# A change to a kernel

A Trainium2 kernel in Tile. Each change is traced through the code before it is run; then its result is given, and at the end why.

## The inputs

From the reference program:

~~~python
D_MODEL = 2048
BATCH = 1
SEQ = 256
DEPTH = 1
D_MIX = D_MODEL
HEAD_DIM = 128
N_Q_HEADS = 8
N_KV_HEADS = 2
GROUP = N_Q_HEADS // N_KV_HEADS
ATTN_W = N_Q_HEADS * HEAD_DIM
LRU_W = D_MIX - ATTN_W
LRU_BLOCKS = 8
LRU_BW = LRU_W // LRU_BLOCKS
LRU_C = 8.0
CONV_W = 4
CONV_LEFT = 2
D_FF = 5632
PLE_DIM = 256
GRID_W = 64
ROPE_THETA = 10000.0
AXIS_DIM = HEAD_DIM // 2
Q_BLOCK = 128
EPS = 1e-6
IN_COLS = ATTN_W + 2 * N_KV_HEADS * HEAD_DIM + 2 * LRU_W
kernel_name = "hymba_style_bidir_attn_rglru_macaron_layer"
_drawn_inputs = setup_inputs
def setup_inputs(seed: int = 0) -> dict:
    key = jax.random.key(seed)
    ks = jax.random.split(key, 32)
    f32 = jnp.float32
    def w(k, shape, fan_in, gain=1.0):
        return jax.random.normal(k, shape, f32) * (gain * fan_in ** -0.5)
    def gain(k, shape):
        return jnp.ones(shape, f32) + 0.01 * jax.random.normal(k, shape, f32)
    a0 = jax.random.uniform(ks[20], (DEPTH, 2, LRU_W), f32, 0.9, 0.999)
    sg = a0 ** (1.0 / LRU_C)
    lam = jnp.log(sg) - jnp.log1p(-sg)
    return {
        "x": jax.random.normal(ks[0], (BATCH, SEQ, D_MODEL), f32),
        "p": jax.random.normal(ks[1], (DEPTH, BATCH, SEQ, PLE_DIM), f32),
        "norm_ffn1": gain(ks[2], (DEPTH, D_MODEL)),
        "w1_ffn1": w(ks[3], (DEPTH, D_MODEL, D_FF), D_MODEL),
        "w3_ffn1": w(ks[4], (DEPTH, D_MODEL, D_FF), D_MODEL),
        "w2_ffn1": w(ks[5], (DEPTH, D_FF, D_MODEL), D_FF),
        "norm_mix": gain(ks[6], (DEPTH, D_MODEL)),
        "w_in": w(ks[7], (DEPTH, D_MODEL, IN_COLS), D_MODEL),
        "q_norm": gain(ks[8], (DEPTH, HEAD_DIM)),
        "k_norm": gain(ks[9], (DEPTH, HEAD_DIM)),
        "conv_w": w(ks[10], (DEPTH, CONV_W, LRU_W), CONV_W),
        "conv_b": 0.01 * jax.random.normal(ks[11], (DEPTH, LRU_W), f32),
        "lru_wa": w(ks[12], (DEPTH, 2, LRU_BLOCKS, LRU_BW, LRU_BW), LRU_BW),
        "lru_ba": 0.01 * jax.random.normal(ks[13], (DEPTH, 2, LRU_BLOCKS, LRU_BW), f32),
        "lru_wi": w(ks[14], (DEPTH, 2, LRU_BLOCKS, LRU_BW, LRU_BW), LRU_BW),
        "lru_bi": 0.01 * jax.random.normal(ks[15], (DEPTH, 2, LRU_BLOCKS, LRU_BW), f32),
        "lru_lambda": lam,
        "w_out": w(ks[16], (DEPTH, D_MIX, D_MODEL), D_MIX),
        "norm_ffn2": gain(ks[17], (DEPTH, D_MODEL)),
        "w1_ffn2": w(ks[18], (DEPTH, D_MODEL, D_FF), D_MODEL),
        "w3_ffn2": w(ks[19], (DEPTH, D_MODEL, D_FF), D_MODEL),
        "w2_ffn2": w(ks[21], (DEPTH, D_FF, D_MODEL), D_FF),
        "norm_ple": gain(ks[22], (DEPTH, D_MODEL)),
        "w_ple_gate": w(ks[23], (DEPTH, D_MODEL, D_MODEL), D_MODEL),
        "w_ple_proj": w(ks[24], (DEPTH, PLE_DIM, D_MODEL), PLE_DIM),
        "norm_final": gain(ks[25], (D_MODEL,)),
    }
def setup_inputs(seed=0):
    import zlib
    import numpy as np
    out = dict(_drawn_inputs(seed))
    spreads = {}
    factors = {'norm_ffn1': 8.0,
     'norm_mix': 8.0,
     'q_norm': 35.146,
     'k_norm': 35.557,
     'lru_ba': 64.0,
     'lru_bi': 49.407,
     'norm_ffn2': 200.0,
     'norm_ple': 200.0,
     'norm_final': 161.505,
     'p': 29.903,
     'conv_b': 8.0,
     'w_ple_gate': 46.456,
     'w_ple_proj': 29.737}
    for name, (base, spread) in spreads.items():
        noise = np.random.default_rng([zlib.crc32(name.encode()), seed]).standard_normal(out[name].shape)
        drawn = base * np.exp(spread * noise) if base else spread * noise
        out[name] = __import__('jax').numpy.asarray(drawn.astype(out[name].dtype))
    for name, factor in factors.items():
        out[name] = (out[name] * factor).astype(out[name].dtype)
    return out
~~~

## The kernel

This version passes the check below.

~~~python
import math
from contextlib import contextmanager
import numpy as np
import concourse.bass as bass
import concourse.tile as tile
from concourse import mybir
from concourse.masks import make_identity
from concourse._compat import with_exitstack
F32 = mybir.dt.float32
F32R = mybir.dt.float32r
AF = mybir.ActivationFunctionType
ALU = mybir.AluOpType
AX = mybir.AxisListType
PSUM = bass.MemoryType.PSUM
P = 128
D = 2048
S = 256
NH = S // P
FF = 5632
C = 512
NKD = D // P
NFC = FF // C
EPS = 1e-6
HD = 128
GRID_W = 64
THETA = 10000.0
O_G1, O_GM, O_G2, O_GP = 0, 16, 32, 48
O_BA, O_BI, O_LAM, O_CW, O_CB = 64, 80, 96, 112, 144
N_PAR = 152
@with_exitstack
def hymba_layer(ctx, tc, xT, x, pT, w1a, w3a, w2a, win, lruw, wout, w1b, w3b, w2b,
                wgate, wple, par, qkg, rope, gfin, out):
    nc = tc.nc
    const = ctx.enter_context(tc.tile_pool(name="const", bufs=1))
    wraw = ctx.enter_context(tc.tile_pool(name="wraw", bufs=3))
    wspl = ctx.enter_context(tc.tile_pool(name="wspl", bufs=4))
    act = ctx.enter_context(tc.tile_pool(name="act", bufs=4))
    mid = ctx.enter_context(tc.tile_pool(name="mid", bufs=19))
    tok = ctx.enter_context(tc.tile_pool(name="tok", bufs=7))
    sml = ctx.enter_context(tc.tile_pool(name="sml", bufs=4))
    acc = ctx.enter_context(tc.tile_pool(name="acc", bufs=5, space=PSUM))
    trp = ctx.enter_context(tc.tile_pool(name="trp", bufs=3, space=PSUM))
    def f32(ap):
        return ap.bitcast(F32)
    def flat(ap):
        return ap.rearrange("p a b -> p (a b)")
    def split(src, hi, lo):
        nc.scalar.copy(hi, src)
        nc.vector.tensor_tensor(lo, src, f32(hi), op=ALU.subtract)
    def split_gain(src, gain, hi, lo):
        nc.scalar.activation(hi, src, AF.Copy, scale=gain)
        nc.vector.scalar_tensor_tensor(lo, src, gain, f32(hi), op0=ALU.mult, op1=ALU.subtract)
    def wtiles(src, nk, step=4):
        step = min(step, nk)
        raw = wraw.tile([P, 4, C], F32, tag="raw", name="raw")
        for j in range(0, nk, step):
            nc.sync.dma_start(raw[:, j:j + step, :], src[:, j * C:(j + step) * C].rearrange(
                "p (k n) -> p k n", n=C))
        got = []
        for j in range(0, nk, 2):
            hi = wspl.tile([P, 2, C], F32R, tag="whi", name="whi")
            lo = wspl.tile([P, 2, C], F32R, tag="wlo", name="wlo")
            for i in range(0, 2, min(step, 2)):
                e = i + min(step, 2)
                split(raw[:, j + i:j + e, :], hi[:, i:e, :], lo[:, i:e, :])
            got += [(hi[:, 0, :], lo[:, 0, :]), (hi[:, 1, :], lo[:, 1, :])]
        return got
    @contextmanager
    def later(n):
        at = tc.cur_priority
        tc.cur_priority = at + n
        yield
        tc.cur_priority = at
    def mm3(ps, ah, al, wh, wl, first, last):
        nc.tensor.matmul(ps, lhsT=ah, rhs=wh, start=first, stop=False)
        nc.tensor.matmul(ps, lhsT=ah, rhs=wl, start=False, stop=False)
        nc.tensor.matmul(ps, lhsT=al, rhs=wh, start=False, stop=last)
    def proj(aT, srcs, nk=4, steps=(4, 4, 4, 4)):
        ps = [acc.tile([P, C], F32, tag="acc", name="acc") for _ in range(NH)]
        n = len(srcs)
        for g in range(n):
            if callable(aT[g]):
                aT[g] = aT[g]()
            hi, lo = aT[g]
            ws = wtiles(srcs[g], nk, steps[g % 4])
            for k in range(nk):
                for h in range(NH):
                    cols = slice(h * P, (h + 1) * P)
                    mm3(ps[h], hi[:, k, cols], lo[:, k, cols], *ws[k],
                        first=(g == 0 and k == 0), last=(g == n - 1 and k == nk - 1))
        return ps
    def act_pair(pool, tag):
        return (pool.tile([P, 4, S], F32R, tag=f"{tag}", name=f"{tag}_hi"),
                pool.tile([P, 4, S], F32R, tag=f"{tag}", name=f"{tag}_lo"))
    def act_pair2(tag):
        return (act.tile([P, 4, S], F32R, tag=f"{tag}_hi", name=f"{tag}_hi"),
                act.tile([P, 4, S], F32R, tag=f"{tag}_lo", name=f"{tag}_lo"))
    par_sb = const.tile([P, N_PAR], F32, name="par_sb")
    def first_act(g):
        def make():
            xr = mid.tile([P, 4, S], F32, tag="mid", name="xr")
            step = 2 if g == 0 else 4
            hi, lo = act_pair2("aT")
            for k in range(0, 4, step):
                nc.sync.dma_start(flat(xr[:, k:k + step, :]), xT[g, :, k * S:(k + step) * S])
                if g == 0 and k == 0:
                    nc.sync.dma_start(par_sb, par)
            for k in range(4):
                split_gain(xr[:, k, :], par_sb[:, O_G1 + 4 * g + k:O_G1 + 4 * g + k + 1],
                           hi[:, k, :], lo[:, k, :])
            return hi, lo
        return make
    a1 = [first_act(g) for g in range(4)]
    x_sb = const.tile([P, NH, D], F32, name="x_sb")
    ident = const.tile([P, P], F32, name="ident")
    make_identity(nc, ident)
    mhalf = const.tile([P, 8], F32, name="mhalf")
    nc.gpsimd.memset(mhalf, -0.5)
    def rsqrt(dst, ssum, n, width):
        v = sml.tile([P, 8], F32, tag="rs_v", name="rs_v")[:, :width]
        nc.vector.tensor_scalar(v, ssum, 1.0 / n, EPS, op0=ALU.mult, op1=ALU.add)
        nc.gpsimd.tensor_tensor(dst, v, mhalf[:, :width], op=ALU.pow)
    def square_sum(dst, src):
        junk = tok.tile([P, C], F32, tag="tok", name="junk")
        nc.scalar.activation(junk, src, AF.Square, accum_out=dst)
    def new_ssq():
        return sml.tile([P, NH, 4], F32, tag="ssq", name="ssq", bufs=2)
    def inv_rms(ssq):
        s = sml.tile([P, NH], F32, tag="ssum", name="ssum", bufs=2)
        nc.vector.reduce_sum(s, ssq, axis=AX.X)
        r = sml.tile([P, NH], F32, tag="inv", name="inv", bufs=2)
        rsqrt(r, s, D, NH)
        return r
    def transpose_into(blocks, evac):
        for b in range(2):
            ps = trp.tile([P, 2, S], F32, tag="tr", name="tr")
            for j in range(2):
                for h in range(NH):
                    nc.tensor.transpose(ps[:, j, h * P:(h + 1) * P],
                                        blocks[h][:, (2 * b + j) * P:(2 * b + j + 1) * P], ident)
            evac(b, ps)
    def residual(ps, n, scale):
        for h in range(NH):
            xs = x_sb[:, h, n * C:(n + 1) * C]
            nc.vector.scalar_tensor_tensor(xs, ps[h], scale, xs, op0=ALU.mult, op1=ALU.add)
    def next_act(n, gain_at, ssq):
        hi, lo = act_pair2("aT")
        def evac(b, ps):
            for j in range(2):
                k = 2 * b + j
                at = gain_at + 4 * n + k
                split_gain(ps[:, j, :], par_sb[:, at:at + 1], hi[:, k, :], lo[:, k, :])
        blocks = [x_sb[:, h, n * C:(n + 1) * C] for h in range(NH)]
        transpose_into(blocks, evac)
        for h in range(NH):
            square_sum(ssq[:, h, n:n + 1], blocks[h])
        return hi, lo
    def ffn(aT, norm, w1, w3, w2, gain_at, steps):
        r = None
        for part, (c0, c1) in enumerate(((0, 6), (6, NFC))):
            hT = []
            for c in range(c0, c1):
                pg = proj(aT, [w1[c, g] for g in range(4)], steps=steps if c == 0 else (4, 4, 4, 4))
                if r is None:
                    r = norm()
                sg = []
                for h in range(NH):
                    s = tok.tile([P, C], F32, tag="tok", name="sg")
                    nc.scalar.activation(s, pg[h], AF.Silu, scale=r[:, h:h + 1])
                    sg.append(s)
                pu = proj(aT, [w3[c, g] for g in range(4)])
                hs = []
                for h in range(NH):
                    t = tok.tile([P, C], F32, tag="tok", name="hs")
                    nc.vector.scalar_tensor_tensor(t, pu[h], r[:, h:h + 1], sg[h],
                                                   op0=ALU.mult, op1=ALU.mult)
                    hs.append(t)
                hi, lo = act_pair(mid, "mid")
                transpose_into(hs, lambda b, ps: split(
                    ps, hi[:, 2 * b:2 * b + 2, :], lo[:, 2 * b:2 * b + 2, :]))
                hT.append((hi, lo))
            done = part == 1
            nxt = []
            ssq = new_ssq() if done else None
            for n in range(4):
                ps = proj(hT, [w2[n, g] for g in range(c0, c1)])
                residual(ps, n, 0.5)
                if done:
                    nxt.append(next_act(n, gain_at, ssq))
        return nxt, inv_rms(ssq)
    def first_norm():
        for h in range(NH):
            nc.sync.dma_start(x_sb[:, h, :], x[h * P:(h + 1) * P, :])
        ssq = new_ssq()
        for h in range(NH):
            for n in range(4):
                square_sum(ssq[:, h, n:n + 1], x_sb[:, h, n * C:(n + 1) * C])
        return inv_rms(ssq)
    am, rm = ffn(a1, first_norm, w1a, w3a, w2a, O_GM, (1, 2, 4, 4))
    early = tc.cur_priority
    tc.cur_priority = early - 2000
    qkg_sb = tok.tile([P, C], F32, tag="tok", name="qkg_sb").rearrange("p (a d) -> p a d", d=HD)
    nc.sync.dma_start(qkg_sb, qkg.rearrange("p (a d) -> p a d", d=HD))
    rope_sb = tok.tile([P, C], F32, tag="tok", name="rope_sb")
    nc.sync.dma_start(rope_sb, rope)
    rope_sb = rope_sb.rearrange("p (a h d) -> p a h d", a=2, d=HD)
    tabs = const.tile([P, 2, 2, NH, HD], F32, name="tabs")
    for m in range(2):
        for t in range(2):
            for h in range(NH):
                nc.vector.tensor_mul(tabs[:, m, t, h, :], rope_sb[:, t, h, :], qkg_sb[:, 2 * m + t, :])
    cneg = const.tile([P, 16], F32, name="cneg")
    lam = par_sb[:, O_LAM:O_LAM + 16]
    t0 = sml.tile([P, 16], F32, tag="l0", name="l0", bufs=1)
    t1 = sml.tile([P, 16], F32, tag="l1", name="l1", bufs=1)
    t2 = sml.tile([P, 16], F32, tag="l2", name="l2", bufs=1)
    neg = sml.tile([P, 16], F32, tag="l3", name="l3", bufs=1)
    nc.vector.tensor_scalar(neg, lam, -1.0, None, op0=ALU.mult)
    nc.vector.tensor_tensor(t0, lam, neg, op=ALU.min)
    nc.scalar.activation(t0, t0, AF.Exp)
    nc.vector.tensor_scalar(t1, t0, 2.0, None, op0=ALU.add)
    nc.vector.reciprocal(t1, t1)
    nc.vector.tensor_mul(t0, t0, t1)
    nc.vector.tensor_mul(t1, t0, t0)
    nc.vector.tensor_scalar(t2, t1, 1.0 / 17, 1.0 / 15, op0=ALU.mult, op1=ALU.add)
    for k in (13, 11, 9, 7, 5, 3, 1):
        nc.vector.tensor_mul(t2, t2, t1)
        nc.vector.tensor_scalar(t2, t2, 1.0 / k, None, op0=ALU.add)
    nc.vector.tensor_mul(t2, t2, t0)
    nc.vector.tensor_scalar(neg, neg, 0.0, None, op0=ALU.max)
    nc.vector.scalar_tensor_tensor(t2, t2, 2.0, neg, op0=ALU.mult, op1=ALU.add)
    nc.vector.tensor_scalar(cneg, t2, -8.0, None, op0=ALU.mult)
    chalf = const.tile([P, 16], F32, name="chalf")
    nc.vector.tensor_scalar(chalf, t2, 4.0, None, op0=ALU.mult)
    tc.cur_priority = early
    def mtile(name):
        return mid.tile([P, 4, S], F32, tag="mid", name=name)
    uc, ucs = [], []
    for g in range(2):
        pu = proj(am, [win[3 + g, k] for k in range(4)])
        us = []
        for h in range(NH):
            t = tok.tile([P, C], F32, tag="tok", name="us")
            nc.scalar.activation(t, pu[h], AF.Copy, scale=rm[:, h:h + 1])
            us.append(t)
        u = mtile("uc")
        def conv(b, ps, u=u, g=g):
            for j in range(2):
                k = 2 * b + j
                blk = 4 * g + k
                def w(tap):
                    at = O_CW + 8 * tap + blk
                    return par_sb[:, at:at + 1]
                o, i = u[:, k, :], ps[:, j, :]
                nc.scalar.activation(o, i, AF.Identity, scale=w(2),
                                     bias=par_sb[:, O_CB + blk:O_CB + blk + 1])
                for tap, so, si in ((0, slice(2, S), slice(0, S - 2)),
                                    (1, slice(1, S), slice(0, S - 1)),
                                    (3, slice(0, S - 1), slice(1, S))):
                    nc.vector.scalar_tensor_tensor(o[:, so], i[:, si], w(tap), o[:, so],
                                                   op0=ALU.mult, op1=ALU.add)
        transpose_into(us, conv)
        hi, lo = act_pair(mid, "mid")
        split(u, hi, lo)
        uc.append(u)
        ucs.append((hi, lo))
    hsum = [None, None]
    def gates(d):
        raw = wraw.tile([P, 4, C], F32, tag="raw", name="raw")
        nc.sync.dma_start(raw, lruw[d].rearrange("p (k n) -> p k n", n=C))
        ws = []
        for m in range(2):
            hi = mid.tile([P, 2, C], F32R, tag="mid", name="gw_hi")
            lo = mid.tile([P, 2, C], F32R, tag="mid", name="gw_lo")
            split(raw[:, 2 * m:2 * m + 2, :], hi, lo)
            ws.append((hi, lo))
        made = []
        for g in range(2):
            hi, lo = ucs[g]
            for m in range(2):
                o = mtile("gate")
                wh, wl = ws[m][0][:, g, :], ws[m][1][:, g, :]
                for b in range(2):
                    ps = trp.tile([P, 2, S], F32, tag="tr", name="tr")
                    for j in range(2):
                        k = 2 * b + j
                        wc = slice(k * P, (k + 1) * P)
                        mm3(ps[:, j, :], wh[:, wc], wl[:, wc], hi[:, k, :], lo[:, k, :], True, True)
                    for j in range(2):
                        k = 2 * b + j
                        at = (O_BA, O_BI)[m] + 8 * d + 4 * g + k
                        nc.scalar.activation(o[:, k, :], ps[:, j, :], AF.Sigmoid,
                                             bias=par_sb[:, at:at + 1])
                made.append(o)
        for g in range(2):
            t, i = made[2 * g:2 * g + 2]
            a = mtile("a")
            for k in range(4):
                at = 8 * d + 4 * g + k
                nc.scalar.activation(a[:, k, :], t[:, k, :], AF.Exp, scale=cneg[:, at:at + 1])
                nc.scalar.activation(t[:, k, :], t[:, k, :], AF.Tanh, scale=chalf[:, at:at + 1])
            made.append(a)
        for g in range(2):
            t, i = made[2 * g:2 * g + 2]
            a = made[4 + g]
            nc.scalar.activation(flat(t), flat(t), AF.Sqrt)
            nc.gpsimd.tensor_tensor(flat(i), flat(i), flat(uc[g]), op=ALU.mult)
            nc.vector.scalar_tensor_tensor(flat(t), flat(a), 1.0, flat(t), op0=ALU.add, op1=ALU.mult)
            nc.vector.tensor_mul(flat(t), flat(t), flat(i))
            for k in range(4):
                rev = slice(None, None, -1) if d else slice(None)
                nc.vector.tensor_tensor_scan(i[:, k, rev], a[:, k, rev], t[:, k, rev], 0.0,
                                             op0=ALU.mult, op1=ALU.add)
            if d:
                nc.gpsimd.tensor_tensor(flat(i), flat(i), flat(hsum[g]), op=ALU.add)
            hsum[g] = i
    with later(100):
        gates(0)
    with later(220):
        gates(1)
    def head_rms(src, nh, half):
        ss = sml.tile([P, 4], F32, tag="qss", name="qss")[:, :nh]
        junk = tok.tile([P, C], F32, tag="tok", name="junk")
        for i in range(nh):
            nc.scalar.activation(junk[:, i * HD:(i + 1) * HD], src[:, i * HD:(i + 1) * HD],
                                 AF.Square, accum_out=ss[:, i:i + 1])
        rs = sml.tile([P, 4], F32, tag="qrs", name="qrs")[:, :nh]
        rsqrt(rs, ss, HD, nh)
        return rs
    def rotate(src, nh, half, m):
        sv = src.rearrange("p (h d) -> p h d", d=HD)
        w = nh * HD
        sq = tok.tile([P, C], F32, tag="tok", name="sq")[:, :w].rearrange("p (h d) -> p h d", d=HD)
        cb = tabs[:, m, 0, half, :].unsqueeze(1).broadcast_to([P, nh, HD])
        sb = tabs[:, m, 1, half, :].unsqueeze(1).broadcast_to([P, nh, HD])
        for e in range(2):
            nc.vector.tensor_tensor(sq[:, :, e::2], sv[:, :, 1 - e::2], sb[:, :, e::2], op=ALU.mult)
        nc.vector.tensor_tensor(sv, sv, cb, op=ALU.mult)
        nc.vector.tensor_tensor(sv, sv, sq, op=ALU.add)
        return src
    kv = []
    pkv = proj(am, [win[2, k] for k in range(4)])
    kro = []
    for h in range(NH):
        t = tok.tile([P, C], F32, tag="kv", name="kv", bufs=2)
        nc.scalar.activation(t, pkv[h], AF.Copy, scale=rm[:, h:h + 1])
        kv.append(t)
        rs = head_rms(t[:, 0:2 * HD], 2, h)
        for j in range(2):
            nc.vector.tensor_scalar(t[:, j * HD:(j + 1) * HD], t[:, j * HD:(j + 1) * HD],
                                    rs[:, j:j + 1], None, op0=ALU.mult)
        kro.append(rotate(t[:, 0:2 * HD], 2, h, 1))
    kT = mtile("kT")[:, 0:2, :]
    ps = trp.tile([P, 2, S], F32, tag="tr", name="tr")
    for j in range(2):
        for h in range(NH):
            nc.tensor.transpose(ps[:, j, h * P:(h + 1) * P], kro[h][:, j * P:(j + 1) * P], ident)
    nc.scalar.copy(kT, ps)
    scale = 1.0 / math.sqrt(HD)
    mixT = []
    for qc in range(2):
        pq = proj(am, [win[qc, k] for k in range(4)])
        qro, qsc = [], []
        for h in range(NH):
            t = tok.tile([P, C], F32, tag="tok", name="qs")
            nc.scalar.activation(t, pq[h], AF.Copy, scale=rm[:, h:h + 1])
            rs = head_rms(t, 4, h)
            qs = sml.tile([P, 4], F32, tag="qsc", name="qsc")
            nc.vector.tensor_scalar(qs, rs, scale, None, op0=ALU.mult)
            qsc.append(qs)
            qro.append(rotate(t, 4, h, 0))
        qT = mtile("qT")
        transpose_into(qro, lambda b, ps: nc.scalar.copy(qT[:, 2 * b:2 * b + 2, :], ps))
        hi, lo = act_pair(mid, "mid")
        for hp in range(2):
            pn = []
            for h in range(NH):
                ps = trp.tile([P, 2, S], F32, tag="tr", name="tr")
                for j in range(2):
                    nc.tensor.matmul(ps[:, j, :], lhsT=qT[:, 2 * hp + j, h * P:(h + 1) * P],
                                     rhs=kT[:, qc, :], start=True, stop=True)
                st = sml.tile([P, 4, 2], F32, tag="st", name="st")
                nc.vector.reduce_max(st[:, 0, :], ps, axis=AX.X)
                hq = qsc[h][:, 2 * hp:2 * hp + 2]
                nc.vector.scalar_tensor_tensor(st[:, 1, :], st[:, 0, :], -1.0, hq,
                                               op0=ALU.mult, op1=ALU.mult)
                pt = tok.tile([P, C], F32, tag="tok", name="pt").rearrange("p (j s) -> p j s", s=S)
                for j in range(2):
                    nc.scalar.activation(pt[:, j, :], ps[:, j, :], AF.Exp, scale=hq[:, j:j + 1],
                                         bias=st[:, 1, j:j + 1], accum_out=st[:, 2, j:j + 1])
                nc.vector.reciprocal(st[:, 3, :], st[:, 2, :])
                for j in range(2):
                    nc.vector.tensor_scalar(pt[:, j, :], pt[:, j, :], st[:, 3, j:j + 1], None,
                                            op0=ALU.mult)
                pn.append(pt)
            po = trp.tile([P, 2, S], F32, tag="tr", name="po")
            for j in range(2):
                ps = trp.tile([P, 2, S], F32, tag="tr", name="tr")
                for sb in range(2):
                    for h in range(NH):
                        nc.tensor.transpose(ps[:, sb, h * P:(h + 1) * P],
                                            pn[h][:, j, sb * P:(sb + 1) * P], ident)
                pT_sb = tok.tile([P, C], F32, tag="tok", name="pT_sb").rearrange("p (j s) -> p j s", s=S)
                nc.scalar.copy(pT_sb, ps)
                for sb in range(2):
                    nc.tensor.matmul(po[:, j, :], lhsT=kv[sb][:, (2 + qc) * HD:(3 + qc) * HD],
                                     rhs=pT_sb[:, sb, :], start=sb == 0, stop=sb == 1)
            split(po, hi[:, 2 * hp:2 * hp + 2, :], lo[:, 2 * hp:2 * hp + 2, :])
        mixT.append((hi, lo))
    for g in range(2):
        py = proj(am, [win[5 + g, k] for k in range(4)])
        ys = []
        for h in range(NH):
            t = tok.tile([P, C], F32, tag="tok", name="ys")
            nc.scalar.activation(t, py[h], AF.Gelu_apprx_tanh, scale=rm[:, h:h + 1])
            ys.append(t)
        hi, lo = act_pair(mid, "mid")
        hs = hsum[g]
        def times(b, ps, hs=hs, hi=hi, lo=lo):
            part = hs[:, 2 * b:2 * b + 2, :]
            nc.vector.tensor_tensor(part, ps, part, op=ALU.mult)
            split(part, hi[:, 2 * b:2 * b + 2, :], lo[:, 2 * b:2 * b + 2, :])
        transpose_into(ys, times)
        mixT.append((hi, lo))
    a2, ssq2 = [], new_ssq()
    for n in range(4):
        ps = proj(mixT, [wout[n, g] for g in range(4)])
        residual(ps, n, 1.0)
        a2.append(next_act(n, O_G2, ssq2))
    r2 = inv_rms(ssq2)
    ap, rp = ffn(a2, lambda: r2, w1b, w3b, w2b, O_GP, (4, 4, 4, 4))
    pr = wraw.tile([P, 4, C], F32, tag="raw", name="raw")
    nc.sync.dma_start(pr[:, 0, :], pT)
    pp = mid.tile([P, 4, S], F32R, tag="mid", name="pp")
    split(pr[:, 0, :].rearrange("p (k t) -> p k t", t=S), pp[:, 0:2, :], pp[:, 2:4, :])
    gf = []
    for n in range(2):
        t = mtile("gf")
        nc.sync.dma_start(flat(t), gfin[n * 1024:(n + 1) * 1024].partition_broadcast(P))
        gf += [flat(t[:, 0:2, :]), flat(t[:, 2:4, :])]
    ssq3 = new_ssq()
    def embed(n):
        pe = []
        for ps in proj([(pp[:, 0:2, :], pp[:, 2:4, :])], [wple[n]], nk=2):
            t = tok.tile([P, C], F32, tag="tok", name="pe")
            nc.scalar.copy(t, ps)
            pe.append(t)
        return pe
    def gated(n, h, ps, pe):
        xs = x_sb[:, h, n * C:(n + 1) * C]
        s = tok.tile([P, C], F32, tag="tok", name="gs")
        nc.scalar.activation(s, ps, AF.Sigmoid, scale=rp[:, h:h + 1])
        nc.vector.tensor_mul(s, s, pe)
        nc.vector.tensor_add(xs, xs, s)
        square_sum(ssq3[:, h, n:n + 1], xs)
        return xs
    for n in range(3):
        pe = embed(n)
        pg = proj(ap, [wgate[n, g] for g in range(4)])
        for h in range(NH):
            xs = gated(n, h, pg[h], pe[h])
            nc.vector.tensor_mul(xs, xs, gf[n])
    pe = embed(3)
    held = []
    for g in range(4):
        raw = wraw.tile([P, 4, C], F32, tag="raw", name="raw")
        nc.sync.dma_start(raw, wgate[3, g].rearrange("p (k n) -> p k n", n=C))
        for j in range(0, 4, 2):
            hi = mid.tile([P, 2, C], F32R, tag="mid", name="wh_hi")
            lo = mid.tile([P, 2, C], F32R, tag="mid", name="wh_lo")
            split(raw[:, j:j + 2, :], hi, lo)
            held += [(hi[:, 0, :], lo[:, 0, :]), (hi[:, 1, :], lo[:, 1, :])]
    for h in range(NH):
        ps = acc.tile([P, C], F32, tag="acc", name="acc")
        for k in range(NKD):
            hi, lo = ap[k // 4]
            cols = slice(h * P, (h + 1) * P)
            mm3(ps, hi[:, k % 4, cols], lo[:, k % 4, cols], *held[k], first=k == 0, last=k == NKD - 1)
        xs = gated(3, h, ps, pe[h])
        ss = sml.tile([P, 1], F32, tag="fss", name="fss")
        nc.vector.reduce_sum(ss, ssq3[:, h, :], axis=AX.X)
        rf = sml.tile([P, 1], F32, tag="frs", name="frs")
        rsqrt(rf, ss, D, 1)
        for n in (3, 0, 1, 2):
            xs = x_sb[:, h, n * C:(n + 1) * C]
            if n == 3:
                nc.vector.scalar_tensor_tensor(xs, xs, rf, gf[3], op0=ALU.mult, op1=ALU.mult)
            elif n == 2:
                nc.vector.tensor_scalar(xs, xs, rf, None, op0=ALU.mult)
            else:
                nc.scalar.activation(xs, xs, AF.Copy, scale=rf)
            nc.sync.dma_start(out[h * P:(h + 1) * P, n * C:(n + 1) * C], xs)
def _tiles(w, kg=4):
    k, n = w.shape
    t = w.reshape(k // (kg * P), kg, P, n // C, C).transpose(3, 0, 2, 1, 4)
    return np.ascontiguousarray(t).reshape(n // C, k // (kg * P), P, kg * C)
def _cols(v):
    return np.ascontiguousarray(v.reshape(-1, P).T)
def _rope_tables():
    f = np.float32
    rows = S // GRID_W
    r = np.repeat(np.arange(rows, dtype=f), GRID_W)
    c = np.tile(np.arange(GRID_W, dtype=f), rows)
    ax = HD // 2
    inv = np.power(f(THETA), -np.arange(0, ax, 2, dtype=f) / f(ax)).astype(f)
    ang = np.concatenate([r[:, None] * inv, c[:, None] * inv], axis=-1).astype(f)
    cos, sin = np.cos(ang), np.sin(ang)
    cf = np.repeat(cos, 2, axis=-1)
    sf = np.stack([-sin, sin], axis=-1).reshape(S, HD)
    both = np.stack([cf, sf]).reshape(2, NH, P, HD).transpose(2, 0, 1, 3)
    return np.ascontiguousarray(both.reshape(P, 2 * NH * HD).astype(f))
def kernel(x, p, norm_ffn1, w1_ffn1, w3_ffn1, w2_ffn1, norm_mix, w_in, q_norm, k_norm,
           conv_w, conv_b, lru_wa, lru_ba, lru_wi, lru_bi, lru_lambda, w_out,
           norm_ffn2, w1_ffn2, w3_ffn2, w2_ffn2, norm_ple, w_ple_gate, w_ple_proj, norm_final):
    import concourse.bacc as bacc
    from concourse.bass_utils import run_bass_kernel_spmd
    A = np.asarray
    x0 = A(x)[0]
    lru = np.stack([A(lru_wa)[0], A(lru_wi)[0]]).reshape(2, 2, 2, 4, P, P)
    lru = np.ascontiguousarray(lru.transpose(1, 4, 0, 2, 3, 5)).reshape(2, P, 4 * C)
    par = np.concatenate([_cols(A(v)[0]) for v in (norm_ffn1, norm_mix, norm_ffn2, norm_ple, lru_ba,
                                                   lru_bi, lru_lambda, conv_w, conv_b)], axis=1)
    def swapped(v):
        return v.reshape(-1, 2)[:, ::-1].reshape(-1)
    qn, kn = A(q_norm)[0], A(k_norm)[0]
    qkg = np.concatenate([qn, swapped(qn), kn, swapped(kn)])
    arrays = {
        "xT": np.ascontiguousarray(x0.T.reshape(4, 4, P, S).transpose(0, 2, 1, 3)).reshape(4, P, 4 * S),
        "x": x0,
        "pT": np.ascontiguousarray(A(p)[0, 0].T.reshape(2, P, S).transpose(1, 0, 2)).reshape(P, 2 * S),
        "w1a": _tiles(A(w1_ffn1)[0]), "w3a": _tiles(A(w3_ffn1)[0]), "w2a": _tiles(A(w2_ffn1)[0]),
        "win": _tiles(A(w_in)[0]),
        "lruw": lru,
        "wout": _tiles(A(w_out)[0]),
        "w1b": _tiles(A(w1_ffn2)[0]), "w3b": _tiles(A(w3_ffn2)[0]), "w2b": _tiles(A(w2_ffn2)[0]),
        "wgate": _tiles(A(w_ple_gate)[0]),
        "wple": _tiles(A(w_ple_proj)[0], 2)[:, 0],
        "par": par,
        "qkg": np.broadcast_to(qkg, (P, 4 * HD)),
        "rope": _rope_tables(),
        "gfin": A(norm_final),
    }
    nc = bacc.Bacc("TRN2", target_bir_lowering=False, num_devices=1)
    sent, args = {}, []
    for name, a in arrays.items():
        a = np.ascontiguousarray(a)
        sent[f"in_{name}"] = a
        args.append(nc.dram_tensor(f"in_{name}", a.shape, mybir.dt.from_np(a.dtype), kind="ExternalInput").ap())
    args.append(nc.dram_tensor("out_0", (S, D), F32, kind="ExternalOutput").ap())
    with tile.TileContext(nc, schedule_with_timeline_sim=True) as tc:
        hymba_layer(tc, *args)
    r = run_bass_kernel_spmd(nc, [sent], core_ids=[0])
    return r.results[0]["out_0"].reshape(1, S, D)
~~~

## The check

Each version is built for the chip and then run in the instruction-level simulator with its race detector on. The run must end, and the outputs must be finite and agree with the reference within bounds. A version can fail by a data race, a semaphore race, a deadlock, NaN or inf, wrong values, a read of memory that it has not written, or a refusal by the build. The simulator fills memory that was never written with NaN and refuses most reads of bytes that still belong to an earlier tile. Tile gives a tile its slot at its first write; tiles of one tag take their slots in the order in which the code first writes them, while other ready work may be reordered; a deadlock over slots is found when the kernel is built.

## Change 1, to the kernel above

~~~diff
--- before.py
+++ after.py
@@ -27,6 +27,7 @@
 O_G1, O_GM, O_G2, O_GP = 0, 16, 32, 48
 O_BA, O_BI, O_LAM, O_CW, O_CB = 64, 80, 96, 112, 144
 N_PAR = 152
+LATER = 0
 @with_exitstack
 def hymba_layer(ctx, tc, xT, x, pT, w1a, w3a, w2a, win, lruw, wout, w1b, w3b, w2b,
                 wgate, wple, par, qkg, rope, gfin, out):
@@ -50,11 +51,12 @@
     def split_gain(src, gain, hi, lo):
         nc.scalar.activation(hi, src, AF.Copy, scale=gain)
         nc.vector.scalar_tensor_tensor(lo, src, gain, f32(hi), op0=ALU.mult, op1=ALU.subtract)
+    newest = [None]
     def wtiles(src, nk, step=4):
         step = min(step, nk)
         raw = wraw.tile([P, 4, C], F32, tag="raw", name="raw")
         for j in range(0, nk, step):
-            nc.sync.dma_start(raw[:, j:j + step, :], src[:, j * C:(j + step) * C].rearrange(
+            newest[0] = nc.sync.dma_start(raw[:, j:j + step, :], src[:, j * C:(j + step) * C].rearrange(
                 "p (k n) -> p k n", n=C))
         got = []
         for j in range(0, nk, 2):
@@ -230,21 +232,12 @@
     nc.vector.tensor_scalar(neg, neg, 0.0, None, op0=ALU.max)
     nc.vector.scalar_tensor_tensor(t2, t2, 2.0, neg, op0=ALU.mult, op1=ALU.add)
     nc.vector.tensor_scalar(cneg, t2, -8.0, None, op0=ALU.mult)
-    chalf = const.tile([P, 16], F32, name="chalf")
-    nc.vector.tensor_scalar(chalf, t2, 4.0, None, op0=ALU.mult)
     tc.cur_priority = early
     def mtile(name):
         return mid.tile([P, 4, S], F32, tag="mid", name=name)
-    uc, ucs = [], []
-    for g in range(2):
-        pu = proj(am, [win[3 + g, k] for k in range(4)])
-        us = []
-        for h in range(NH):
-            t = tok.tile([P, C], F32, tag="tok", name="us")
-            nc.scalar.activation(t, pu[h], AF.Copy, scale=rm[:, h:h + 1])
-            us.append(t)
+    def conv(us):
         u = mtile("uc")
-        def conv(b, ps, u=u, g=g):
+        def taps(b, ps):
             for j in range(2):
                 k = 2 * b + j
                 blk = 4 * g + k
@@ -259,65 +252,69 @@
                                     (3, slice(0, S - 1), slice(1, S))):
                     nc.vector.scalar_tensor_tensor(o[:, so], i[:, si], w(tap), o[:, so],
                                                    op0=ALU.mult, op1=ALU.add)
-        transpose_into(us, conv)
+        transpose_into(us, taps)
         hi, lo = act_pair(mid, "mid")
         split(u, hi, lo)
-        uc.append(u)
-        ucs.append((hi, lo))
-    hsum = [None, None]
-    def gates(d):
+        return u, hi, lo
+    def scans(g, u, hi, lo):
         raw = wraw.tile([P, 4, C], F32, tag="raw", name="raw")
-        nc.sync.dma_start(raw, lruw[d].rearrange("p (k n) -> p k n", n=C))
-        ws = []
-        for m in range(2):
-            hi = mid.tile([P, 2, C], F32R, tag="mid", name="gw_hi")
-            lo = mid.tile([P, 2, C], F32R, tag="mid", name="gw_lo")
-            split(raw[:, 2 * m:2 * m + 2, :], hi, lo)
-            ws.append((hi, lo))
-        made = []
-        for g in range(2):
-            hi, lo = ucs[g]
+        load = nc.sync.dma_start(raw, lruw[g].rearrange("p (k n) -> p k n", n=C))
+        tc.add_manual_dep(newest[0].ins, load.ins.name, mybir.DependencyInfo(
+            mybir.DependencyClass.NoSync, mybir.DependencyReason.DATA), reason="loads in order")
+        r, i = [], []
+        for d in range(2):
+            wh = mid.tile([P, 2, C], F32R, tag="mid", name="gw_hi")
+            wl = mid.tile([P, 2, C], F32R, tag="mid", name="gw_lo")
+            split(raw[:, 2 * d:2 * d + 2, :], wh, wl)
             for m in range(2):
                 o = mtile("gate")
-                wh, wl = ws[m][0][:, g, :], ws[m][1][:, g, :]
                 for b in range(2):
                     ps = trp.tile([P, 2, S], F32, tag="tr", name="tr")
                     for j in range(2):
                         k = 2 * b + j
                         wc = slice(k * P, (k + 1) * P)
-                        mm3(ps[:, j, :], wh[:, wc], wl[:, wc], hi[:, k, :], lo[:, k, :], True, True)
+                        mm3(ps[:, j, :], wh[:, m, wc], wl[:, m, wc], hi[:, k, :], lo[:, k, :],
+                            True, True)
                     for j in range(2):
                         k = 2 * b + j
                         at = (O_BA, O_BI)[m] + 8 * d + 4 * g + k
                         nc.scalar.activation(o[:, k, :], ps[:, j, :], AF.Sigmoid,
                                              bias=par_sb[:, at:at + 1])
-                made.append(o)
-        for g in range(2):
-            t, i = made[2 * g:2 * g + 2]
-            a = mtile("a")
-            for k in range(4):
-                at = 8 * d + 4 * g + k
-                nc.scalar.activation(a[:, k, :], t[:, k, :], AF.Exp, scale=cneg[:, at:at + 1])
-                nc.scalar.activation(t[:, k, :], t[:, k, :], AF.Tanh, scale=chalf[:, at:at + 1])
-            made.append(a)
-        for g in range(2):
-            t, i = made[2 * g:2 * g + 2]
-            a = made[4 + g]
-            nc.scalar.activation(flat(t), flat(t), AF.Sqrt)
-            nc.gpsimd.tensor_tensor(flat(i), flat(i), flat(uc[g]), op=ALU.mult)
-            nc.vector.scalar_tensor_tensor(flat(t), flat(a), 1.0, flat(t), op0=ALU.add, op1=ALU.mult)
-            nc.vector.tensor_mul(flat(t), flat(t), flat(i))
+                (r, i)[m].append(o)
+        a = []
+        for d in range(2):
+            t = mtile("a")
+            cb = cneg[:, 8 * d + 4 * g:8 * d + 4 * g + 4].unsqueeze(2).broadcast_to([P, 4, S])
+            nc.gpsimd.tensor_tensor(r[d], r[d], cb, op=ALU.mult)
+            nc.scalar.activation(flat(t), flat(r[d]), AF.Exp)
+            nc.scalar.activation(flat(r[d]), flat(r[d]), AF.Tanh, scale=-0.5)
+            a.append(t)
+        for d in range(2):
+            nc.scalar.activation(flat(r[d]), flat(r[d]), AF.Sqrt)
+            nc.gpsimd.tensor_tensor(flat(i[d]), flat(i[d]), flat(u), op=ALU.mult)
+            nc.vector.scalar_tensor_tensor(flat(r[d]), flat(a[d]), 1.0, flat(r[d]),
+                                           op0=ALU.add, op1=ALU.mult)
+            nc.vector.tensor_mul(flat(r[d]), flat(r[d]), flat(i[d]))
             for k in range(4):
                 rev = slice(None, None, -1) if d else slice(None)
-                nc.vector.tensor_tensor_scan(i[:, k, rev], a[:, k, rev], t[:, k, rev], 0.0,
+                nc.vector.tensor_tensor_scan(i[d][:, k, rev], a[d][:, k, rev], r[d][:, k, rev], 0.0,
                                              op0=ALU.mult, op1=ALU.add)
-            if d:
-                nc.gpsimd.tensor_tensor(flat(i), flat(i), flat(hsum[g]), op=ALU.add)
-            hsum[g] = i
-    with later(100):
-        gates(0)
-    with later(220):
-        gates(1)
+        nc.gpsimd.tensor_tensor(flat(i[0]), flat(i[0]), flat(i[1]), op=ALU.add)
+        return i[0]
+    def token_major(ps, func):
+        got = []
+        for h in range(NH):
+            t = tok.tile([P, C], F32, tag="tok", name="us")
+            nc.scalar.activation(t, ps[h], func, scale=rm[:, h:h + 1])
+            got.append(t)
+        return got
+    ucs, hsum = [], []
+    for g in range(2):
+        us = token_major(proj(am, [win[3 + g, k] for k in range(4)]), AF.Copy)
+        if g:
+            with later(LATER):
+                hsum.append(scans(0, *ucs[0]))
+        ucs.append(conv(us))
     def head_rms(src, nh, half):
         ss = sml.tile([P, 4], F32, tag="qss", name="qss")[:, :nh]
         junk = tok.tile([P, C], F32, tag="tok", name="junk")
@@ -356,6 +353,8 @@
         for h in range(NH):
             nc.tensor.transpose(ps[:, j, h * P:(h + 1) * P], kro[h][:, j * P:(j + 1) * P], ident)
     nc.scalar.copy(kT, ps)
+    with later(LATER):
+        hsum.append(scans(1, *ucs[1]))
     scale = 1.0 / math.sqrt(HD)
     mixT = []
     for qc in range(2):
@@ -408,12 +407,7 @@
             split(po, hi[:, 2 * hp:2 * hp + 2, :], lo[:, 2 * hp:2 * hp + 2, :])
         mixT.append((hi, lo))
     for g in range(2):
-        py = proj(am, [win[5 + g, k] for k in range(4)])
-        ys = []
-        for h in range(NH):
-            t = tok.tile([P, C], F32, tag="tok", name="ys")
-            nc.scalar.activation(t, py[h], AF.Gelu_apprx_tanh, scale=rm[:, h:h + 1])
-            ys.append(t)
+        ys = token_major(proj(am, [win[5 + g, k] for k in range(4)]), AF.Gelu_apprx_tanh)
         hi, lo = act_pair(mid, "mid")
         hs = hsum[g]
         def times(b, ps, hs=hs, hi=hi, lo=lo):
@@ -517,7 +511,7 @@
     A = np.asarray
     x0 = A(x)[0]
     lru = np.stack([A(lru_wa)[0], A(lru_wi)[0]]).reshape(2, 2, 2, 4, P, P)
-    lru = np.ascontiguousarray(lru.transpose(1, 4, 0, 2, 3, 5)).reshape(2, P, 4 * C)
+    lru = np.ascontiguousarray(lru.transpose(2, 4, 1, 0, 3, 5)).reshape(2, P, 4 * C)
     par = np.concatenate([_cols(A(v)[0]) for v in (norm_ffn1, norm_mix, norm_ffn2, norm_ple, lru_ba,
                                                    lru_bi, lru_lambda, conv_w, conv_b)], axis=1)
     def swapped(v):
~~~

### Trace

1. The hunks, in the diff's order.
   - New constant `LATER = 0`, and a list `newest` that records each `wtiles` load.
   - `chalf` (const, [P,16]) is removed.
   - `conv` becomes a function returning `u, hi, lo` (three `mid` tiles), with an inner `taps` that no longer binds `g` by default argument.
   - `gates(d)` becomes `scans(g, u, hi, lo)`: one `raw` load, a manual dependency, both directions in one call, and tags `mid`, `raw` and `tr`.
   - The decay gains a GpSimd multiply by a broadcast `cneg`, and Tanh takes scale -0.5.
   - `token_major` replaces two evacuation loops (`tok`).
   - `scans(0)` is traced before `conv` of group 1, and `scans(1)` after `kT`.
   - The host transpose of `lru` changes.

2. Names. Does `blk = 4 * g + k` in `taps` see the right `g`? `conv` assigns no `g`, so the name resolves to the enclosing kernel function's loop variable. `transpose_into(us, taps)` calls its evac at once, during iteration `g`. `scans` has its own parameter `g`, and `proj` has a local one, so neither rebinds it. At g=0 the blocks are 0..3, and at g=1 they are 4..7, the same `par_sb` columns as before. `w(tap)` is called in the same trip. Closed.

3. Host layout against device slices. The stack reshapes to (m, d, g, k, in, out). The new `transpose(2, 4, 1, 0, 3, 5)` gives (g, in, d, m, k, out), then (2, P, 2048), so `raw[:, 2*d + m, k*128 + out]`. The code splits `raw[:, 2 * d:2 * d + 2, :]` into `wh, wl` and reads `wh[:, m, wc]`. First trip d=0, m=0, k=0: index 0, columns 0..127. Middle trip d=1, m=0, k=2: index 2, columns 256..383. Last trip d=1, m=1, k=3: index 3, columns 384..511. The bias column is `(O_BA, O_BI)[m] + 8 * d + 4 * g + k`; for d=1, g=1, m=1, k=3 that is 80+15=95, the last input-gate bias. All agree.

4. The algebra. Before: a = exp(cneg·r), t = tanh(chalf·r), with cneg = -8·t2 and chalf = 4·t2. Now `r[d]` becomes cneg·r, Exp reads it unscaled, and Tanh with -0.5 gives tanh(4·t2·r), the same argument. Is Exp issued before Tanh overwrites `r[d]`? Both are ScalarE instructions on one tile, and Tile tracks the read-then-write; the read-modify-write on GpSimd is ordered by Tile likewise. sqrt(tanh)·(1+a) remains sqrt(1-a²). At r=0 the product is -0, and -0.5 turns it to +0, so Sqrt sees no negative. t2 is positive, so the Tanh argument is never negative. No NaN path appears.

5. New operand legality. `cneg[:, 8d+4g:8d+4g+4].unsqueeze(2).broadcast_to([P, 4, S])` is a step-0 inner read, matching `r[d]` of [P,4,256]. For d=1, g=1 the columns are 12..15, inside 16. All three operands are fp32 in SBUF; the Trainium skill says PSUM is barred to GpSimd, and no PSUM operand is here. `cneg` is fully written by one VectorE instruction before either `scans`, and Tile sees the read. `chalf` has no remaining reader.

6. Scan and sum. For each d, `i[d]` is multiplied by `u` and read into `r[d]`; then `tensor_tensor_scan` overwrites `i[d]` from `a[d]` and `r[d]`, with `rev` for d=1. The output is a different tile from its inputs. `i[0] += i[1]` follows both. `hsum` receives group 0 at the second loop trip and group 1 after `kT`, so `hsum[g]` in `times` indexes correctly.

7. Slots of `mid`, 19 buffers of 4 KiB. Could live tiles exceed 19 in code order? After g=0: uc, hi, lo = 3. `scans(0)`: each d takes wh, wl and two gates, 8 in all, total 11; two `a` tiles make 13 with nothing released. All but `i[0]` have their last use inside the call. `conv` of group 1 adds 3 and `kT` adds 1. At `scans(1)` the necessary holdings are hsum0, uc1, hi1, lo1, kT = 5, plus 10 = 15. In attention: hsum0, hsum1, kT, qT and growing mix pairs, at most 4+4 before the y groups, then up to 8 pair tiles and an hsum. Under 19 throughout.

8. Other tags. `scans` touches no `tok` tile, so the two `us` tiles held across `scans(0)` leave five. `tr` has three banks and `scans` holds one at a time; each evacuation is ScalarE reading, and the next start comes on another tile or after release. `acc` pairs are drained by `token_major` with no dependence on `scans`. `raw` has three buffers, each consumed by its splits. The `kv` pair stays live across `scans(1)` under its own tag of two.

9. PSUM bits. Each `mm3(ps[:, j, :], ..., True, True)` closes its group of three before j=1 starts. The Trainium skill (PSUM page) says a start clears bits, not data, over the bank; j=0's finished sums survive. No group is left open.

10. Priorities. `later(0)` saves `tc.cur_priority` and restores it on leaving, so the scans and the following code get overlapping priorities. Does the interleaving starve a slot? First writes of a tag keep code order, and step 7 shows that order fits, so the earliest unissued instruction can always proceed.

11. The manual edge: `tc.add_manual_dep(newest[0].ins, load.ins.name, ...NoSync...)`. At `scans(0)` `newest` is the load for `win[4,3]`; at `scans(1)` it is `win[2,3]`. Read as from the earlier load to the later, as the argument names and the reason "loads in order" suggest, it agrees with the `raw` tag's order on the same queue, so it adds no cycle. Were the edge to make the earlier wait for the later, the `raw` order would oppose it. The printed lines do not settle the direction beyond the names; this stays a residual doubt about the build. It is NoSync, but both DMAs write different tiles, so no data order rests on it.

12. Weighing. Indices, algebra, layout and slots all close. The riskiest new access is the regrouped weight read `wh[:, m, wc]`, closed by `lru.transpose(2, 4, 1, 0, 3, 5)`. The remaining doubt is a deadlock through the manual edge if its direction is reversed. The forecast is a pass.

Verdict before the run: it passes the check (chance of passing: 83 in 100).

### Result

The version deadlocked.

~~~text
DeadlockException: Deadlock detected!
  line 544, in kernel: with tile.TileContext(nc, schedule_with_timeline_sim=True) as tc:
~~~

## Trying a fix

Step 11 described this cycle. The DeadlockException names no instruction; likely the first argument of `add_manual_dep` is the waiter, so the `win[4,3]` load waits for the `lruw[0]` load that follows it in `raw` order. `scans(1)` repeats this with `win[2,3]`. A repair can exchange the ends.

~~~diff
--- before.py
+++ after.py
@@ -260,5 +260,5 @@
         raw = wraw.tile([P, 4, C], F32, tag="raw", name="raw")
         load = nc.sync.dma_start(raw, lruw[g].rearrange("p (k n) -> p k n", n=C))
-        tc.add_manual_dep(newest[0].ins, load.ins.name, mybir.DependencyInfo(
+        tc.add_manual_dep(load.ins, newest[0].ins.name, mybir.DependencyInfo(
             mybir.DependencyClass.NoSync, mybir.DependencyReason.DATA), reason="loads in order")
         r, i = [], []
~~~

With the ends exchanged, each `lruw` load waits for the `wtiles` load already written before it, which agrees with the order of `raw`, so both calls of `scans` lose the cycle and the loads stay in order. No tile, slot or index is added. The risk is that the direction was right and a slot count of `mid`, `tok` or `tr` is the real cause; counted in code order, 19, 7 and 3 buffers suffice. A wrong value hidden by the deadlock is less likely. Chance of passing: 88 in 100.

The patched version passed the check.

The pass confirms that the direction of the edge was the fault, and it bears out the try's guess about which argument waits, which no printed line states. The patch cures the fault for the check and gives up no part of the change; `scans` is the one place that makes such an edge. The one hunk serves both calls, and neither was tested alone. The patched version was not run on a chip.

## Why change 1 failed

The deciding rule is the check's own: tiles of one tag are first written in the order in which the code writes them, so an edge that makes an earlier such write wait for a later one closes a cycle. Which argument waits follows from the two runs, since exchanging the two ends is all that separates them. Before the change there was no manual edge that could oppose the order of tag `raw`.

On a chip. The build stops while the instructions are being ordered, so no program exists and nothing reaches a chip.

The trace in hindsight. Step 11 went wrong. It reached the exact line and wrote the failing case itself: "Were the edge to make the earlier wait for the later, the `raw` order would oppose it." It had already taken the edge "from the earlier load to the later, as the argument names and the reason" suggest, though the printed call names neither argument, only `newest[0].ins` and `load.ins.name`. The asymmetry was a clue: the first argument is an instruction object that can receive a dependency, the second only a name to be recorded on it. That favours the first as the one that waits. A certain deadlock under one reading deserved more than 17 percent.

Step 10's "the earliest unissued instruction can always proceed" left out the edge examined next. Step 7's total for `scans(0)`, 13, holds: 3, plus 8, plus 2. Steps 3, 4 and 7 hold, and the patched version keeps the lines they rest on.

To carry over. When a change adds a manual dependency, settle which argument waits, and compare that direction with the orders already in force, the first writes of each tag among them. An edge that makes an earlier first write of a tag wait, directly or through other instructions, for a later first write of the same tag is a deadlock at build.
